# Moving the split of two output-projection weight jobs from the Pool engine to the Scalar and Vector engines

A Trainium2 kernel in raw Bass, reviewed for correctness before it was run.

## The reference

~~~python
import math
import jax, jax.numpy as jnp
from jax import lax
import numpy as np
D_MODEL = 1024
BATCH = 1
SEQ = 512
DEPTH = 1
D_MIX = 2 * D_MODEL
SSD_INNER = D_MIX // 2
SSD_HEAD_DIM = 64
SSD_HEADS = SSD_INNER // SSD_HEAD_DIM
SSD_GROUPS = 2
SSD_HEADS_PER_GROUP = SSD_HEADS // SSD_GROUPS
SSD_STATE = 128
CONV_WIDTH = 4
CONV_DIM = SSD_INNER + 2 * SSD_GROUPS * SSD_STATE
CHUNK = 128
POOL_WINDOWS = (2, 4, 8, 16)
POOL_WIDTH = D_MIX - SSD_INNER
POOL_GROUP_DIM = POOL_WIDTH // len(POOL_WINDOWS)
IN_PROJ_DIM = SSD_INNER + CONV_DIM + SSD_HEADS + POOL_WIDTH
MEM_LEN = 256
XATTN_HEADS = 4
XATTN_HEAD_DIM = D_MODEL // XATTN_HEADS
D_FF = int(math.ceil((8 * D_MODEL / 3) / 256) * 256)
EPS = 1e-6
def rmsnorm(x, g):
    xf = x.astype(jnp.float32)
    y = xf * lax.rsqrt(jnp.mean(xf * xf, axis=-1, keepdims=True) + EPS)
    return (y * g.astype(jnp.float32)).astype(x.dtype)
def causal_depthwise_conv(u, w, b):
    k, c = w.shape
    out = lax.conv_general_dilated(
        u, w[:, None, :].astype(u.dtype), window_strides=(1,), padding=[(k - 1, 0)],
        dimension_numbers=("NWC", "WIO", "NWC"), feature_group_count=c)
    return out + b.astype(u.dtype)
def ssd_chunked(xs, dt, a, bm, cm):
    bsz, s, _, p = xs.shape
    nc = s // CHUNK
    g, hg, n = SSD_GROUPS, SSD_HEADS_PER_GROUP, SSD_STATE
    xc = (xs * dt[..., None]).reshape(bsz, nc, CHUNK, g, hg, p)
    adt = (dt * a).reshape(bsz, nc, CHUNK, g, hg).transpose(0, 3, 4, 1, 2)
    bc = bm.reshape(bsz, nc, CHUNK, g, n)
    cc = cm.reshape(bsz, nc, CHUNK, g, n)
    a_cs = jnp.cumsum(adt, axis=-1)
    causal = jnp.tril(jnp.ones((CHUNK, CHUNK), dtype=bool))
    seg = jnp.exp(jnp.where(causal, a_cs[..., :, None] - a_cs[..., None, :], -jnp.inf))
    cb = jnp.einsum("bclgn,bcsgn->bgcls", cc, bc)
    y_diag = jnp.einsum("bghcls,bcsghp->bclghp", cb[:, :, None] * seg, xc)
    decay_states = jnp.exp(a_cs[..., -1:] - a_cs)
    states = jnp.einsum("bcsgn,bghcs,bcsghp->bcghpn", bc, decay_states, xc)
    chunk_decay = jnp.exp(a_cs[..., -1])
    def step(carry, inp):
        st, dec = inp
        return dec[..., None, None] * carry + st, carry
    init = jnp.zeros((bsz, g, hg, p, n), jnp.float32)
    _, prev = lax.scan(step, init, (jnp.moveaxis(states, 1, 0), jnp.moveaxis(chunk_decay, -1, 0)))
    y_off = jnp.einsum("bclgn,cbghpn,bghcl->bclghp", cc, prev, jnp.exp(a_cs))
    return (y_diag + y_off).reshape(bsz, s, SSD_HEADS, p)
def multi_scale_pool(v, pool_w, pool_scale):
    bsz, s, _ = v.shape
    vg = v.astype(jnp.float32).reshape(bsz, s, len(POOL_WINDOWS), POOL_GROUP_DIM)
    cs0 = jnp.concatenate([jnp.zeros_like(vg[:, :1]), jnp.cumsum(vg, axis=1)], axis=1)
    pos1 = jnp.arange(1, s + 1, dtype=jnp.float32)
    outs = []
    for gi, w in enumerate(POOL_WINDOWS):
        c = cs0[:, :, gi]
        lower = jnp.pad(c[:, :s + 1 - w], ((0, 0), (w - 1, 0), (0, 0)))
        count = jnp.minimum(pos1, float(w))[None, :, None]
        outs.append((c[:, 1:] - lower) / count - vg[:, :, gi])
    d = jnp.stack(outs, axis=2)
    out = jnp.einsum("bsgc,gcd->bsgd", d, pool_w.astype(jnp.float32)).reshape(bsz, s, POOL_WIDTH)
    return (out * pool_scale.astype(jnp.float32)).astype(v.dtype)
def hybrid_mixer(u, w_in, conv_w, conv_b, dt_bias, a_log, d_skip, ssd_norm, pool_w, pool_scale, w_out):
    bsz, s, _ = u.shape
    proj = u @ w_in
    z, xbc, dt_raw, v = jnp.split(
        proj, [SSD_INNER, SSD_INNER + CONV_DIM, SSD_INNER + CONV_DIM + SSD_HEADS], axis=-1)
    xbc = jax.nn.silu(causal_depthwise_conv(xbc, conv_w, conv_b)).astype(jnp.float32)
    xs, bm, cm = jnp.split(xbc, [SSD_INNER, SSD_INNER + SSD_GROUPS * SSD_STATE], axis=-1)
    xs = xs.reshape(bsz, s, SSD_HEADS, SSD_HEAD_DIM)
    bm = bm.reshape(bsz, s, SSD_GROUPS, SSD_STATE)
    cm = cm.reshape(bsz, s, SSD_GROUPS, SSD_STATE)
    dt = jax.nn.softplus(dt_raw.astype(jnp.float32) + dt_bias.astype(jnp.float32))
    a = -jnp.exp(a_log.astype(jnp.float32))
    y = ssd_chunked(xs, dt, a, bm, cm)
    y = y + d_skip.astype(jnp.float32)[:, None] * xs
    y = y.reshape(bsz, s, SSD_INNER) * jax.nn.silu(z.astype(jnp.float32))
    y_ssd = rmsnorm(y, ssd_norm).astype(u.dtype)
    y_pool = multi_scale_pool(v, pool_w, pool_scale)
    return jnp.concatenate([y_ssd, y_pool], axis=-1) @ w_out
def memory_cross_attention(q_in, m_in, w_q, w_kv, w_o):
    bsz, s, _ = q_in.shape
    q = (q_in @ w_q).reshape(bsz, s, XATTN_HEADS, XATTN_HEAD_DIM)
    k, v = jnp.split(m_in @ w_kv, 2, axis=-1)
    k = k.reshape(bsz, -1, XATTN_HEADS, XATTN_HEAD_DIM)
    v = v.reshape(bsz, -1, XATTN_HEADS, XATTN_HEAD_DIM)
    scores = jnp.einsum("bshd,bmhd->bhsm", q.astype(jnp.float32), k.astype(jnp.float32))
    probs = jax.nn.softmax(scores * (XATTN_HEAD_DIM ** -0.5), axis=-1).astype(v.dtype)
    o = jnp.einsum("bhsm,bmhd->bshd", probs, v).reshape(bsz, s, D_MODEL)
    return o @ w_o
def swiglu(u, w_gate_up, w_down):
    gate, up = jnp.split(u @ w_gate_up, 2, axis=-1)
    return (jax.nn.silu(gate) * up) @ w_down
def first_inputs(seed: int = 0) -> dict:
    key = jax.random.key(seed)
    ks = iter(jax.random.split(key, 32))
    f32 = jnp.float32
    def nrm(shape, fan_in):
        return jax.random.normal(next(ks), shape, f32) * (fan_in ** -0.5)
    def gain(shape):
        return 1.0 + 0.02 * jax.random.normal(next(ks), shape, f32)
    L = DEPTH
    x = jax.random.normal(next(ks), (BATCH, SEQ, D_MODEL), f32)
    mem = jax.random.normal(next(ks), (BATCH, MEM_LEN, D_MODEL), f32)
    dt0 = jnp.exp(jax.random.uniform(next(ks), (L, SSD_HEADS), f32, math.log(1e-3), math.log(1e-1)))
    dt_bias = dt0 + jnp.log(-jnp.expm1(-dt0))
    a_log = jnp.log(jax.random.uniform(next(ks), (L, SSD_HEADS), f32, 1.0, 16.0))
    return {
        "x": x,
        "mem": mem,
        "mix_norm": gain((L, D_MODEL)),
        "w_in": nrm((L, D_MODEL, IN_PROJ_DIM), D_MODEL),
        "conv_w": nrm((L, CONV_WIDTH, CONV_DIM), CONV_WIDTH),
        "conv_b": 0.02 * jax.random.normal(next(ks), (L, CONV_DIM), f32),
        "dt_bias": dt_bias,
        "a_log": a_log,
        "d_skip": gain((L, SSD_HEADS)),
        "ssd_norm": gain((L, SSD_INNER)),
        "pool_w": nrm((L, len(POOL_WINDOWS), POOL_GROUP_DIM, POOL_GROUP_DIM), POOL_GROUP_DIM),
        "pool_scale": gain((L, POOL_WIDTH)),
        "w_out_mix": nrm((L, D_MIX, D_MODEL), D_MIX),
        "xattn_norm": gain((L, D_MODEL)),
        "mem_norm": gain((L, D_MODEL)),
        "w_q": nrm((L, D_MODEL, D_MODEL), D_MODEL),
        "w_kv": nrm((L, D_MODEL, 2 * D_MODEL), D_MODEL),
        "w_o": nrm((L, D_MODEL, D_MODEL), D_MODEL),
        "ffn_norm": gain((L, D_MODEL)),
        "w_gate_up": nrm((L, D_MODEL, 2 * D_FF), D_MODEL),
        "w_down": nrm((L, D_FF, D_MODEL), D_FF),
        "final_norm": gain((D_MODEL,)),
    }
def first_block(x, mem, mix_norm, w_in, conv_w, conv_b, dt_bias, a_log, d_skip, ssd_norm,
              pool_w, pool_scale, w_out_mix, xattn_norm, mem_norm, w_q, w_kv, w_o,
              ffn_norm, w_gate_up, w_down, final_norm):
    h = x
    for l in range(DEPTH):
        h = h + hybrid_mixer(rmsnorm(h, mix_norm[l]), w_in[l], conv_w[l], conv_b[l], dt_bias[l],
                             a_log[l], d_skip[l], ssd_norm[l], pool_w[l], pool_scale[l], w_out_mix[l])
        h = h + memory_cross_attention(rmsnorm(h, xattn_norm[l]), rmsnorm(mem, mem_norm[l]),
                                       w_q[l], w_kv[l], w_o[l])
        h = h + swiglu(rmsnorm(h, ffn_norm[l]), w_gate_up[l], w_down[l])
    return rmsnorm(h, final_norm)
DEPTH_2 = 2
CHUNK_2 = 64
Q_BLOCK = 128
N_MIXERS = 2
HEAD_DIM = 128
N_MEM = 256
MEM_HEADS = 4
MEM_WIDTH = MEM_HEADS * HEAD_DIM
MIX_WIDTH = 2 * D_MODEL
CONV_WIDTH_2 = MIX_WIDTH - MEM_WIDTH
CONV_KERNEL = 31
ATT_HEADS = (MIX_WIDTH - MEM_WIDTH) // HEAD_DIM
ATT_WIDTH = ATT_HEADS * HEAD_DIM
IDX_HEADS = 8
IDX_DIM = 64
TOPK_MAX = 256
ALPHA = (2 * DEPTH_2) ** 0.25
BETA = (8 * DEPTH_2) ** -0.25
LN_EPS = 1e-5
NEG = -1e30
A_SIZES = (2 * CONV_WIDTH_2, MEM_WIDTH, MIX_WIDTH)
B_SIZES = (ATT_WIDTH, HEAD_DIM, HEAD_DIM, IDX_HEADS * IDX_DIM, IDX_DIM, IDX_HEADS, MEM_WIDTH, MIX_WIDTH)
A_IN = sum(A_SIZES)
B_IN = sum(B_SIZES)
def split_cols(h, sizes):
    return jnp.split(h, [int(c) for c in np.cumsum(sizes)[:-1]], axis=-1)
def layer_norm(x, g, b):
    xf = x.astype(jnp.float32)
    mu = xf.mean(-1, keepdims=True)
    var = jnp.square(xf - mu).mean(-1, keepdims=True)
    return ((xf - mu) * lax.rsqrt(var + LN_EPS) * g.astype(jnp.float32) + b.astype(jnp.float32)).astype(x.dtype)
def alibi_slopes(n):
    p = 2 ** int(math.floor(math.log2(n)))
    base = [2.0 ** (-8.0 * (i + 1) / p) for i in range(p)]
    extra = [2.0 ** (-4.0 * (2 * i + 1) / p) for i in range(n - p)]
    return jnp.asarray(base + extra, dtype=jnp.float32)
def mem_cross_attention(q, mem_n, w_mkv):
    B, T, _ = q.shape
    k, v = jnp.split(mem_n @ w_mkv, 2, axis=-1)
    q = q.reshape(B, T, MEM_HEADS, HEAD_DIM)
    k = k.reshape(B, -1, MEM_HEADS, HEAD_DIM)
    v = v.reshape(B, -1, MEM_HEADS, HEAD_DIM)
    s = jnp.einsum('bthd,bnhd->bhtn', q, k).astype(jnp.float32) * (HEAD_DIM ** -0.5)
    p = jax.nn.softmax(s, axis=-1).astype(v.dtype)
    return jnp.einsum('bhtn,bnhd->bthd', p, v).reshape(B, T, MEM_WIDTH)
def conformer_conv(u, conv_w, conv_b, g, b):
    a, gl = jnp.split(u, 2, axis=-1)
    h = a * jax.nn.sigmoid(gl)
    h = jnp.pad(h, ((0, 0), (CONV_KERNEL - 1, 0), (0, 0)))
    h = lax.conv_general_dilated(h, conv_w[:, None, :].astype(h.dtype), (1,), 'VALID',
                                 dimension_numbers=('NWC', 'WIO', 'NWC'),
                                 feature_group_count=CONV_WIDTH_2) + conv_b
    return jax.nn.silu(layer_norm(h, g, b))
def dsa_attention(q, k, v, q_idx, k_idx, w_idx):
    B, T = q.shape[:2]
    topk = min(TOPK_MAX, T // 4)
    nb = T // Q_BLOCK
    slopes = alibi_slopes(ATT_HEADS)
    key_chunk = jnp.arange(T, dtype=jnp.int32) // CHUNK_2
    scale = HEAD_DIM ** -0.5
    def to_blocks(a):
        return jnp.moveaxis(a.reshape(B, nb, Q_BLOCK, *a.shape[2:]), 1, 0)
    def block(args):
        qb, qib, wb, start = args
        qpos = start + jnp.arange(Q_BLOCK, dtype=jnp.int32)
        qchunk = qpos // CHUNK_2
        admiss = key_chunk[None, :] <= qchunk[:, None]
        iscore = jax.nn.relu(jnp.einsum('bqhd,bsd->bqhs', qib, k_idx).astype(jnp.float32))
        iscore = jnp.einsum('bqh,bqhs->bqs', wb.astype(jnp.float32), iscore)
        iscore = jnp.where(admiss[None], iscore, NEG)
        _, sel = lax.top_k(iscore, topk)
        valid = key_chunk[sel] <= qchunk[None, :, None]
        kg = jax.vmap(lambda kb, ib: kb[ib])(k, sel)
        vg = jax.vmap(lambda vb, ib: vb[ib])(v, sel)
        dist = jnp.abs(qpos[None, :, None] - sel).astype(jnp.float32)
        logits = jnp.einsum('bqhd,bqkd->bqhk', qb, kg).astype(jnp.float32) * scale
        logits = logits - slopes[None, None, :, None] * dist[:, :, None, :]
        logits = jnp.where(valid[:, :, None, :], logits, NEG)
        p = jax.nn.softmax(logits, axis=-1).astype(vg.dtype)
        return jnp.einsum('bqhk,bqkd->bqhd', p, vg)
    starts = jnp.arange(nb, dtype=jnp.int32) * Q_BLOCK
    out = lax.map(block, (to_blocks(q), to_blocks(q_idx), to_blocks(w_idx), starts))
    return jnp.moveaxis(out, 0, 1).reshape(B, T, ATT_WIDTH)
def second_inputs(seed: int = 0) -> dict:
    key = jax.random.key(seed)
    ks = jax.random.split(key, 24)
    n_a = (DEPTH_2 + 1) // 2
    n_b = DEPTH_2 // 2
    nrm = lambda k, shape, s: jax.random.normal(k, shape, jnp.float32) * s
    return {
        "x": nrm(ks[0], (BATCH, SEQ, D_MODEL), 1.0),
        "mem": nrm(ks[1], (BATCH, N_MEM, D_MODEL), 1.0),
        "mem_ln_g": 1.0 + nrm(ks[2], (D_MODEL,), 0.05),
        "mem_ln_b": nrm(ks[3], (D_MODEL,), 0.01),
        "a_w_in": nrm(ks[4], (n_a, D_MODEL, A_IN), D_MODEL ** -0.5),
        "a_conv_w": nrm(ks[5], (n_a, CONV_KERNEL, CONV_WIDTH_2), CONV_KERNEL ** -0.5),
        "a_conv_b": nrm(ks[6], (n_a, CONV_WIDTH_2), 0.01),
        "a_ln_g": 1.0 + nrm(ks[7], (n_a, CONV_WIDTH_2), 0.05),
        "a_ln_b": nrm(ks[8], (n_a, CONV_WIDTH_2), 0.01),
        "a_w_mkv": nrm(ks[9], (n_a, D_MODEL, 2 * MEM_WIDTH), D_MODEL ** -0.5),
        "a_w_out": nrm(ks[10], (n_a, MIX_WIDTH, D_MODEL), BETA * MIX_WIDTH ** -0.5),
        "a_post_g": 1.0 + nrm(ks[11], (n_a, D_MODEL), 0.05),
        "a_post_b": nrm(ks[12], (n_a, D_MODEL), 0.01),
        "b_w_in": nrm(ks[13], (n_b, D_MODEL, B_IN), D_MODEL ** -0.5),
        "b_w_mkv": nrm(ks[14], (n_b, D_MODEL, 2 * MEM_WIDTH), D_MODEL ** -0.5),
        "b_w_out": nrm(ks[15], (n_b, MIX_WIDTH, D_MODEL), BETA * MIX_WIDTH ** -0.5),
        "b_post_g": 1.0 + nrm(ks[16], (n_b, D_MODEL), 0.05),
        "b_post_b": nrm(ks[17], (n_b, D_MODEL), 0.01),
    }
def second_block(x, mem, mem_ln_g, mem_ln_b, a_w_in, a_conv_w, a_conv_b, a_ln_g, a_ln_b,
              a_w_mkv, a_w_out, a_post_g, a_post_b, b_w_in, b_w_mkv, b_w_out,
              b_post_g, b_post_b):
    B, T, _ = x.shape
    mem_n = layer_norm(mem, mem_ln_g, mem_ln_b)
    for i in range(DEPTH_2):
        j = i // N_MIXERS
        if i % N_MIXERS == 0:
            u, qm, gate = split_cols(x @ a_w_in[j], A_SIZES)
            y_mix = conformer_conv(u, a_conv_w[j], a_conv_b[j], a_ln_g[j], a_ln_b[j])
            w_mkv, w_out, pg, pb = a_w_mkv[j], a_w_out[j], a_post_g[j], a_post_b[j]
        else:
            q, k, v, qi, ki, wi, qm, gate = split_cols(x @ b_w_in[j], B_SIZES)
            y_mix = dsa_attention(q.reshape(B, T, ATT_HEADS, HEAD_DIM), k, v,
                                  qi.reshape(B, T, IDX_HEADS, IDX_DIM), ki, wi)
            w_mkv, w_out, pg, pb = b_w_mkv[j], b_w_out[j], b_post_g[j], b_post_b[j]
        y_mem = mem_cross_attention(qm, mem_n, w_mkv)
        y = jnp.concatenate([y_mix, y_mem], axis=-1) * jax.nn.silu(gate)
        x = layer_norm(ALPHA * x + y @ w_out, pg, pb)
    return x
def setup_inputs(seed=0):
    out = dict(first_inputs(seed))
    for name, value in second_inputs(seed + 1).items():
        if name != "x":
            out[name + "_2"] = value
    return out
def reference(
    x, mem, mix_norm, w_in, conv_w, conv_b, dt_bias, a_log, d_skip, ssd_norm, pool_w,
    pool_scale, w_out_mix, xattn_norm, mem_norm, w_q, w_kv, w_o, ffn_norm, w_gate_up, w_down,
    final_norm, mem_2, mem_ln_g_2, mem_ln_b_2, a_w_in_2, a_conv_w_2, a_conv_b_2, a_ln_g_2,
    a_ln_b_2, a_w_mkv_2, a_w_out_2, a_post_g_2, a_post_b_2, b_w_in_2, b_w_mkv_2, b_w_out_2,
    b_post_g_2, b_post_b_2,
):
    x = first_block(
        x, mem, mix_norm, w_in, conv_w, conv_b, dt_bias, a_log, d_skip, ssd_norm, pool_w,
        pool_scale, w_out_mix, xattn_norm, mem_norm, w_q, w_kv, w_o, ffn_norm, w_gate_up,
        w_down, final_norm,
    )
    return second_block(
        x, mem_2, mem_ln_g_2, mem_ln_b_2, a_w_in_2, a_conv_w_2, a_conv_b_2, a_ln_g_2, a_ln_b_2,
        a_w_mkv_2, a_w_out_2, a_post_g_2, a_post_b_2, b_w_in_2, b_w_mkv_2, b_w_out_2,
        b_post_g_2, b_post_b_2,
    )
_drawn_inputs = setup_inputs
def setup_inputs(seed=0):
    import zlib
    import numpy as np
    out = dict(_drawn_inputs(seed))
    spreads = {}
    factors = {'conv_b': 2.897,
     'd_skip': 5.67,
     'ssd_norm': 4.102,
     'pool_scale': 4.26,
     'xattn_norm': 8.0,
     'mem_norm': 8.0,
     'ffn_norm': 3.824,
     'mem_2': 3.003,
     'mem_ln_g_2': 8.0,
     'mem_ln_b_2': 8.0,
     'a_conv_b_2': 8.0,
     'a_ln_g_2': 5.576,
     'a_ln_b_2': 8.0,
     'a_w_mkv_2': 3.614,
     'a_post_b_2': 4.059,
     'b_w_mkv_2': 4.921,
     'b_post_b_2': 5.681}
    for name, (base, spread) in spreads.items():
        noise = np.random.default_rng([zlib.crc32(name.encode()), seed]).standard_normal(out[name].shape)
        drawn = base * np.exp(spread * noise) if base else spread * noise
        out[name] = __import__('jax').numpy.asarray(drawn.astype(out[name].dtype))
    for name, factor in factors.items():
        out[name] = (out[name] * factor).astype(out[name].dtype)
    return out
~~~

## The kernel before

This version passed the check below.

Parts that the change does not touch are left out, as marked.

~~~python
from contextlib import ExitStack
import numpy as np
import concourse.bass as bass
from concourse import mybir
ALU = mybir.AluOpType
ACT = mybir.ActivationFunctionType
AX = mybir.AxisListType
F32 = mybir.dt.float32
F32R = mybir.dt.float32r
P = 128
D = 1024
DT = D // P
T = 512
TT = T // P
MEM = 256
MT = MEM // P
KT = 8
WC = 256
EPS = 1e-6
LN_EPS = 1e-5
SSD_INNER = 1024
HEADS = 16
HD = 64
GROUPS = 2
HPG = HEADS // GROUPS
STATE = 128
CONV_DIM = SSD_INNER + 2 * GROUPS * STATE
XT = CONV_DIM // P
XS = SSD_INNER // P
CHUNKS = T // P
WINDOWS = (2, 4, 8, 16)
PAD = 15
D_FF = 2816
XH_ = 4
Z0, XBC0, DT0, V0 = 0, 1024, 2560, 2576
CW = 1536
CT_ = CW // P
TAPS = 31
MH_ = 4
AH = 12
IH = 8
ID = 64
TOPK = 128
ALPHA = 4 ** 0.25
NEG = -1e30
FAR = 1e34
TAKEN = -3.0e38
SLOPES = [2.0 ** -(i + 1) for i in range(8)] + [2.0 ** (-0.5 * (2 * i + 1)) for i in range(4)]
# ... lines 49 to 54 left out
FF_CHUNKS = [8, 8, 6]
GLU_1 = 10
CONV_DVE = [0, 2, 4, 6, 8, 5, 7, 9, 10, 11]
Y_FIRST = [12, 13, 14, 15, 0, 1, 2, 3]
CONV_POOL = [1, 3]
JOBS, N_JOBS = plan(
# ... lines 61 to 69 left out
SLOT_UNITS = [[(0, 0)], [(1, 0)], [(0, 1), (1, 1)], [(2, 0)], [(0, 2), (1, 2)], [(2, 1)], [(2, 2)], [(3, 0)], [(3, 1)], [(3, 2)]]
N_SLOTS = len(SLOT_UNITS) + 3
UNITS = [x for s in SLOT_UNITS for x in s]
SLOT_OF = [n for n, s in enumerate(SLOT_UNITS) for _ in s]
# ... lines 74 to 81 left out
TASKS, N_TASKS = plan(
# ... lines 83 to 100 left out
TAPS_AFTER = taps_after()
CONV_FROM, CONV_TO = TASKS["ms0_0"], TASKS["a_mean"]
BANK, BEFORE, CONV_BEFORE = [], [], []
# ... lines 104 to 115 left out
PARAM_SETS = [
# ... lines 117 to 123 left out
SET_ROWS = [sum(r for _, _, r in s) for s in PARAM_SETS]
COL = {}
# ... lines 126 to 130 left out
N_COLS = _c
def program(nc, A, out):
    with ExitStack() as ctx:
        def sem(name):
            return ctx.enter_context(nc.semaphore(name))
        top = [nc.sbuf_base + 31 & ~31]
        ctx.enter_context(nc.sbuf_tensor("sbuf_map", [P, (nc.sbuf_usable_end - top[0]) // 4 - 16], F32))
# ... lines 138 to 145 left out
        KB = 1024
# ... lines 147 to 181 left out
        ROW = PAD + T + 1
# ... lines 183 to 217 left out
        HP = TAPS - 1
# ... lines 219 to 236 left out
        W_OF = [(qb + 1) * P for qb in range(TT)]
        M_AT = [0, P, 3 * P, 6 * P]
        mask = at("mask", [P, 10 * P], rY + 38 * KB)
        I_AT = [None, 0, 2 * P, 5 * P]
# ... lines 241 to 275 left out
        g_bank = ctx.enter_context(nc.psum_tensor("g_bank", [P, 4, T], F32))
        t_bank = ctx.enter_context(nc.psum_tensor("t_bank", [P, 4, T], F32))
# ... lines 278 to 291 left out
        sq_ready, sq_used = sem("sq_ready"), sem("sq_used")
        std_ready = sem("std_ready")
        nt_ready, nhi_ready, nlo_ready = sem("nt_ready"), sem("nhi_ready"), sem("nlo_ready")
        k1_ready, v1_ready = sem("k1_ready"), sem("v1_ready")
        pads = sem("pads")
        raw_ready = sem("raw_ready")
        conv_ready, silu_ready = sem("conv_ready"), sem("silu_ready")
        xs_ready = sem("xs_ready")
        dtx, sp_e, sp_l, adt_ready = sem("dtx"), sem("sp_e"), sem("sp_l"), sem("adt_ready")
        ac_ready, ac_exp, small_ready = sem("ac_ready"), sem("ac_exp"), sem("small_ready")
        d_hi, d_lo, d_ready, pool_group = sem("d_hi"), sem("d_lo"), sem("d_ready"), sem("pool_group")
        mvar_root, m2_t = sem("mvar_root"), sem("m2_t")
        yp_hi, yp_lo = sem("yp_hi"), sem("yp_lo")
        zs_ready = sem("zs_ready")
        diff_ready, seg_ready, m_ready = sem("diff_ready"), sem("seg_ready"), sem("m_ready")
        cb_ready = sem("cb_ready")
        xdt_ready, prev_ready, prev_used = sem("xdt_ready"), sem("prev_ready"), sem("prev_used")
        y_ready, ysq_ready, yr_ready, yn_ready = sem("y_ready"), sem("ysq_ready"), sem("yr_ready"), sem("yn_ready")
        ys_hi, ys_lo = sem("ys_hi"), sem("ys_lo")
        h_done = sem("h_done")
        q_ready, mx_ready, e_ready, p_ready, pT_ready = sem("q_ready"), sem("mx_ready"), sem("e_ready"), sem("p_ready"), sem("pT_ready")
        o_hi, o_lo = sem("o_hi"), sem("o_lo")
        mem2_n, m2_hi, m2_lo, mvar = sem("mem2_n"), sem("m2_hi"), sem("m2_lo"), sem("mvar")
        sg_ready, ga_ready, ff_hi, ff_lo = sem("sg_ready"), sem("ga_ready"), sem("ff_hi"), sem("ff_lo")
        kv_ready, kv_moved, gs_ready = sem("kv_ready"), sem("kv_moved"), sem("gs_ready")
        out_done = [sem("out_done0"), sem("out_done1")]
        kb_used = sem("kb_used")
        glu_s, conv_done, pads_a = sem("glu_s"), sem("conv_done"), sem("pads_a")
        glu_done, a_hi, tap_chain, pconv_done = sem("glu_done"), sem("a_hi"), sem("tap_chain"), sem("pconv_done")
        a_prod = sem("a_prod")
        qm_ready, gate_ready = sem("qm_ready"), sem("gate_ready")
        mm_max, mm_exp, mm_prob, mm_pT, mm_o = sem("mm_max"), sem("mm_exp"), sem("mm_prob"), sem("mm_pT"), sem("mm_o")
        mean_ready, cent_ready, csq_ready, csq_used = sem("mean_ready"), sem("cent_ready"), sem("csq_ready"), sem("csq_used")
        root_ready = sem("root_ready")
        cn_ready, cs_ready, yf_ready, yf_hi, yf_lo = sem("cn_ready"), sem("cs_ready"), sem("yf_ready"), sem("yf_hi"), sem("yf_lo")
        b_in, dist_ready, qi_ready = sem("b_in"), sem("dist_ready"), sem("qi_ready")
        relu_ready, acc_done = sem("relu_ready"), sem("acc_done")
        um_ready, ue_ready, up_ready, uT_ready, uo_ready = sem("um_ready"), sem("ue_ready"), sem("up_ready"), sem("uT_ready"), sem("uo_ready")
        on_ready, fin_ready = sem("on_ready"), sem("fin_ready")
        col = {n: (lambda c: (lambda k: cols[:, c + k:c + k + 1]))(c) for n, c in COL.items()}
        def w_cols(name, c0, k0=0):
            w = A[name][0]
            return lambda c: w[k0 * P:(k0 + KT) * P, bass.ds(c0 + c, WC)].rearrange("(k p) c -> p k c", p=P)
        block = ctx.enter_context(nc.Block())
        @block.sync
        def _(sp):
            def slot_free(j):
                sp.wait_ge(w_split, j - 1)
            def load(j, par, src, kt=KT, c=(0, WC)):
                h = kt // 2
                for a, b in ((0, h), (h, kt)):
                    sp.dma_start(w_raw[:, par, a:b, c[0]:c[1]], src[:, a:b, :]).then_inc(w_loaded[par], 16)
            def stream(base, n, src, step=WC):
                def one(j, par, c, wait=True):
                    if wait:
                        slot_free(j)
                    load(j, par, src(c))
                if base < 2 or n < 4:
                    for i in range(n):
                        one(base + i, (base + i) % 2, i * step, base + i >= 2)
                    return
# ... lines 353 to 399 left out
            for c, n in enumerate(FF_CHUNKS):
                gu = A["w_gate_up"][0].rearrange("(k p) c -> p k c", p=P)
                base = JOBS[f"gu{c}"]
                with sp.Fori(0, n // 2) as t:
                    for i in range(2):
                        par = (base + i) % 2
                        slot_free(t * 2 + (base + i))
                        for h in range(2):
                            src = gu[:, :, bass.ds(t * (2 * P) + (h * D_FF + (f0 + i) * P), P)]
                            sp.dma_start(w_raw[:, par, :, h * P:(h + 1) * P], src).then_inc(w_loaded[par], 16)
                base = JOBS[f"down{c}"]
                dn = A["w_down"][0][f0 * P:(f0 + n) * P, :].rearrange("(k p) c -> p k c", p=P)
# ... lines 412 to 420 left out
            with sp.Fori(0, GLU_1 // 2) as t:
                for i in range(2):
                    par = (base + i) % 2
                    slot_free(t * 2 + (base + i))
                    for h in range(2):
                        sp.dma_start(w_raw[:, par, :, h * P:(h + 1) * P], aw[:, :, bass.ds(t * (2 * P) + (h * CW + i * P), P)]).then_inc(w_loaded[par], 16)
            stream(JOBS["a_qm"], 2, w_cols("a_w_in_2", 2 * CW))
            for i in range(GLU_1, CT_):
                j = JOBS["a_glu2"] + i - GLU_1
                slot_free(j)
                for h in range(2):
                    c = h * CW + i * P
                    sp.dma_start(w_raw[:, j % 2, :, h * P:(h + 1) * P], aw[:, :, c:c + P]).then_inc(w_loaded[j % 2], 16)
            g0 = 2 * CW + MH_ * P
            stream(JOBS["a_gate"], 2, w_cols("a_w_in_2", g0 + CT_ * P))
            stream(JOBS["a_gate"] + 2, 6, w_cols("a_w_in_2", g0))
            def out_halves(base, w):
                for i in range(4):
                    j = base + i
                    slot_free(j)
                    for h, r0 in enumerate((AH, 0)):
                        src = w[r0 * P:(r0 + 4) * P, i * WC:(i + 1) * WC].rearrange("(k p) c -> p k c", p=P)
                        sp.dma_start(w_raw[:, j % 2, 4 * h:4 * h + 4, :], src).then_inc(w_loaded[j % 2], 16)
            out_halves(JOBS["a_out"], A["a_w_out_2"][0])
            stream(JOBS["a_out"] + 4, 4, w_cols("a_w_out_2", 0, 4))
# ... lines 446 to 449 left out
            for n, (c0, src, w) in enumerate(((0, int(o[1]), P), (P, int(o[4]), ID), (P + ID, int(o[4]), ID))):
                sp.dma_start(w_raw[:, j % 2, :, c0:c0 + w], bw[:, :, src:src + w]).then_inc(w_loaded[j % 2], 16)
            j = JOBS["b_v"]
            slot_free(j)
            for n, (c0, src, w) in enumerate(((0, int(o[2]), P), (P, int(o[5]), IH))):
                sp.dma_start(w_raw[:, j % 2, :, c0:c0 + w], bw[:, :, src:src + w]).then_inc(w_loaded[j % 2], 16)
            stream(JOBS["b_qi"], 2, w_cols("b_w_in_2", int(o[3])))
            stream(JOBS["b_qm"], 2, w_cols("b_w_in_2", int(o[6])))
# ... lines 458 to 469 left out
        def _(pool):
            pool_n = [0]
            def link(ins):
                pool_n[0] += 1
                ins.then_inc(pool_chain, 1)
                pool.wait_ge(pool_chain, pool_n[0])
            link(nc.gpsimd.memset(ident[:], 0.0))
            link(nc.gpsimd.affine_select(out=ident[:], in_=ident[:], compare_op=ALU.not_equal, fill=1.0, base=0,
# ... lines 478 to 488 left out
            def split(par):
                nc.gpsimd.tensor_scalar(w_hi[:, par], w_raw[:, par], 1.0, 0.0, ALU.mult, ALU.add).then_inc(pool_chain, 1)
            n0 = pool_n[0]
            def job(j, par, loads, used):
                pool.wait_ge(w_loaded[par], loads)
                if used is not None:
                    pool.wait_ge(w_used, used)
                    pool.nop().then_inc(w_taken, 1)
                split(par)
                pool.wait_ge(pool_chain, j + (n0 + 1))
                for q in range(4):
                    s = slice(2 * q, 2 * q + 2)
                    last = nc.gpsimd.tensor_tensor(w_lo[:, par, s], w_raw[:, par, s], w_hi[:, par, s].bitcast(F32), ALU.subtract)
                last.then_inc(w_split, 1)
            for j in range(2):
                job(j, j, 32, None)
# ... lines 505 to 508 left out
            with pool.Fori(1, a0 // 2 + 1) as t:
                for i in range(2):
                    job(t * 2 + i, i, t * 32 + 32, t * 2 + (i - 1))
            def rest(j, par):
                pool.wait_ge(a_hi, j - a0 - 1)
                for q in range(4):
                    s = slice(2 * q, 2 * q + 2)
                    last = nc.gpsimd.tensor_tensor(w_lo[:, par, s], w_raw[:, par, s], w_hi[:, par, s].bitcast(F32), ALU.subtract)
                last.then_inc(w_split, 1)
            def tap(n):
                tile, k = CONV_POOL[n // TAPS], n % TAPS
                pool.wait_ge(a_prod, n + 1)
                if k in (0, 2):
                    return
                p, acc_k = prod[n % 4], pacc[k // 2 if k < 4 else k % 2]
                if k in (1, 3):
                    if k == 1 and n > TAPS:
                        pool.wait_ge(pconv_done, n // TAPS)
                    nc.gpsimd.tensor_tensor(acc_k[:], prod[(n - 1) % 4][:], p[:], ALU.add).then_inc(tap_chain, 2)
                    return
                pool.wait_ge(tap_chain, n - 1)
                nc.gpsimd.tensor_tensor(acc_k[:], acc_k[:], p[:], ALU.add).then_inc(tap_chain, 1)
                if k == TAPS - 1:
                    pool.wait_ge(tap_chain, n + 1)
                    nc.gpsimd.tensor_tensor(hc[:, tile, HP:HP + T], pacc[0][:], pacc[1][:], ALU.add).then_inc(pconv_done, 1)
            for j in range(a0 + 2, a1):
                rest(j, j % 2)
                for n in TAPS_AFTER[j - a0]:
                    tap(n)
            pool.nop().then_inc(pool_chain, a1 - a0 - 2)
            with pool.Fori(a1 // 2, odd // 2) as t:
                for i in range(2):
                    job(t * 2 + i, i, t * 32 + 32, t * 2 + (i - 1))
            pool.wait_ge(mm_o, TT)
            nc.gpsimd.iota(dist_i[:], pattern=[[-1, T]], base=T - P, channel_multiplier=1).then_inc(dist_ready, 1)
            with pool.Fori(odd // 2, N_JOBS // 2) as t:
                for i in range(2):
                    job(t * 2 + i, i, t * 32 + (32 + 16 * (i == 0)), t * 2 + (i - 1))
        @block.tensor
        def _(pe):
            def slot(j, par, free):
                pe.wait_ge(w_split, j + 1)
                if free is not None:
                    pe.wait_ge(g_free[par], free)
            def products_T(par, hi, lo, kt=KT, n=T, k0=0, x0=0, pair=None):
                pair = par if pair is None else pair
                for f in range(2):
                    for k in range(kt):
                        ws = slice(f * P, (f + 1) * P)
                        for q, (ww, xx) in enumerate(((w_hi, hi), (w_hi, lo), (w_lo, hi))):
                            xk = xx(x0 + k) if callable(xx) else xx[:, x0 + k, 0:n]
                            last = nc.tensor.matmul(g_bank[:, 2 * pair + f, 0:n], ww[:, par, k0 + k, ws], xk,
                                                    start=(k == 0 and q == 0), stop=(k == kt - 1 and q == 2))
                return last
            def products_as_ready(j, hi, lo, wait, kt=KT, k0=0):
                par = j % 2
                slot(j, par, j // 2)
                for k in range(kt):
                    wait(k)
                    for f in range(2):
                        ws = slice(f * P, (f + 1) * P)
                        for q, (ww, xx) in enumerate(((w_hi, hi), (w_hi, lo), (w_lo, hi))):
                            last = nc.tensor.matmul(g_bank[:, 2 * par + f, :], ww[:, par, k, ws], xx[:, k0 + k, :],
                                                    start=(k == 0 and q == 0), stop=(k == kt - 1 and q == 2))
                last.then_inc(w_used, 1)
            def products_nat(par, hi, lo, mt, n=WC):
                for m in range(mt):
# ... lines 576 to 581 left out
            def jobs(base, n, work):
                def one(j, par, free):
                    slot(j, par, free)
                    work(par).then_inc(w_used, 1)
                if base < 2 or n < 4:
                    for i in range(n):
# ... lines 588 to 699 left out
            pe.wait_ge(yp_lo, 8)
            pe.nop().then_inc(w_used, 1)
            for c in range(CHUNKS):
                pe.wait_ge(xdt_ready, c + 1)
# ... lines 704 to 854 left out
            def out_first(base, parts, lo0):
# ... lines 856 to 858 left out
                for k in range(KT):
                    pe.wait_ge(yf_lo, lo0 + k + 1)
                    for f in range(2):
                        ws = slice(f * P, (f + 1) * P)
                        for q, (ww, xx) in enumerate(((w_hi, hi), (w_hi, lo), (w_lo, hi))):
                            last = nc.tensor.matmul(g_bank[:, 2 * (base % 2) + f, :], ww[:, base % 2, k, ws], xx(k),
                                                    start=(k == 0 and q == 0), stop=(k == KT - 1 and q == 2))
                last.then_inc(w_used, 1)
                jobs(base + 1, 3, lambda par: products_T(par, hi, lo))
            out_first(JOBS["a_out"], a_parts, 0)
            products_as_ready(JOBS["a_out"] + 4, x_hi, x_lo, lambda k: pe.wait_ge(yf_lo, 8 + k + 1))
            jobs(JOBS["a_out"] + 5, 3, lambda par: products_T(par, x_hi, x_lo))
            def layer_norm_stats(name, layer):
# ... lines 872 to 947 left out
        def _(act):
# ... lines 949 to 972 left out
            def evac_pair(j, dst):
                act.wait_ge(w_used, j + 1)
            act.wait_ge(in_mem1, 16)
            act.wait_ge(in_small, 16 * sum(len(s) for s in PARAM_SETS))
# ... lines 977 to 1007 left out
            for i in range(4):
                norm_hi(0, 2 * i)
                norm_hi(0, 2 * i + 1)
                j = JOBS["kv1_k"] + i
                act.wait_ge(w_used, j + 1)
                copy(k1[:, 2 * i:2 * i + 2, :], g_bank[:, 2 * (j % 2):2 * (j % 2) + 2, 0:MEM]).then_inc(g_free[j % 2], 1)
            for i in range(4):
                j = JOBS["kv1_v"] + i
                act.wait_ge(w_used, j + 1)
                link(copy(v1[:, :, i * WC:(i + 1) * WC], g_bank[:, 2 * (j % 2), :].rearrange("p (m c) -> p m c", m=MT)))
                act.nop().then_inc(g_free[j % 2], 1)
# ... lines 1019 to 1022 left out
            def raw_pair(i, base):
                j = base + i
                act.wait_ge(w_used, j + 1)
                for f in range(2):
                    r = raw_n[0]
# ... lines 1028 to 1091 left out
            for i in range(4):
                if i == 2:
                    decay(0)
                j = JOBS["z"] + i
                act.wait_ge(w_used, j + 1)
                for b in range(2):
                    ins = nc.scalar.activation(zs[:, 2 * b:2 * b + 2, i * WC:(i + 1) * WC],
# ... lines 1099 to 1148 left out
            def kv_evac(j, values, i, k_, v_):
                act.wait_ge(w_used, j + 1)
                if values:
                    link(copy(v_[:, :, i * WC:(i + 1) * WC], g_bank[:, 2 * (j % 2), :].rearrange("p (m c) -> p m c", m=MT)))
# ... lines 1153 to 1212 left out
            def weights_hi(j):
                if j < a1:
                    act.wait_ge(w_loaded[j % 2], 32 * (j // 2 + 1))
                    nc.scalar.activation(w_hi[:, j % 2], w_raw[:, j % 2], ACT.Copy).then_inc(a_hi, 1)
            def tap_products(j):
                if j < a1:
# ... lines 1219 to 1232 left out
            def glu_sigmoid(j, i):
                act.wait_ge(w_used, j + 1)
                nc.scalar.activation(nring[:, i % 2, :], g_bank[:, 2 * (j % 2) + 1, :], ACT.Sigmoid).then_inc(glu_s, 1)
            for i in range(GLU_1):
# ... lines 1237 to 1239 left out
            def qm_evac(layer, i, base):
                j = base + i
                act.wait_ge(w_used, j + 1)
                link(copy(qmT[:, 2 * i:2 * i + 2, :], g_bank[:, 2 * (j % 2):2 * (j % 2) + 2, :]))
                act.nop().then_inc(g_free[j % 2], 1)
                act.nop().then_inc(qm_ready, 1)
            def gate_evac(j, tile):
                act.wait_ge(w_used, j + 1)
                link(nc.scalar.activation(gates[:, tile:tile + 2, :], g_bank[:, 2 * (j % 2):2 * (j % 2) + 2, :], ACT.Silu))
                act.nop().then_inc(g_free[j % 2], 1)
# ... lines 1250 to 1303 left out
                b = ready(i)
                link(copy(mean[:], b, 1.0 / width))
                act.nop().then_inc(t_free[BANK[i]], 1)
                act.nop().then_inc(mean_ready, 1)
            def centred_squares(src, n, base, used0):
                for k in range(n):
                    act.wait_ge(cent_ready, base + k + 1)
                    if k >= 2:
                        act.wait_ge(csq_used, used0 + k - 1)
                    nc.scalar.activation(nring[:, k % 2, :], src(k), ACT.Square).then_inc(csq_ready, 1)
            def root_of(task, width):
                i = TASKS[task]
                b = ready(i)
                link(nc.scalar.activation(rstd[:], b, ACT.Sqrt, bias=eps[:, 1:2], scale=1.0 / width))
                act.nop().then_inc(t_free[BANK[i]], 1)
                act.nop().then_inc(root_ready, 1)
            def y_hi_part_a(n, k):
                act.wait_ge(yf_ready, n + 1)
                copy(a_parts(k)[0], a_product(k)).then_inc(yf_hi, 1)
            mean_of("a_mean", CW)
            for k in range(CT_):
                act.wait_ge(cent_ready, k + 1)
                if k >= len(sqa):
                    act.wait_ge(csq_used, k - len(sqa) + 1)
                nc.scalar.activation(sqa[k % len(sqa)], hc[:, k, HP:HP + T], ACT.Square).then_inc(csq_ready, 1)
                if k == len(sqa) - 1:
                    for n in range(MH_):
                        y_hi_part_a(n, AH + n)
            root_of("a_var", CW)
            gate_evac(JOBS["a_gate"] + 7, 10)
            for k in range(CT_):
                act.wait_ge(cn_ready, k + 1)
                nc.scalar.activation(hc[:, k, HP:HP + T], hc[:, k, HP:HP + T], ACT.Silu, bias=col["a_ln_b"](k),
                                     scale=col["a_ln_g"](k)).then_inc(cs_ready, 1)
                if k:
                    y_hi_part_a(4 + k - 1, k - 1)
            y_hi_part_a(4 + CT_ - 1, CT_ - 1)
            def layer_norm(name, layer, last_norm):
                mean_of(f"mean_{name}", D)
                centred_squares(lambda k: hT[:, k, :], DT, CT_ + DT * layer, (CT_ - 1) + (DT - 1) * layer)
                root_of(f"var_{name}", D)
                for k in range(DT):
                    act.wait_ge(nt_ready, (2 + layer) * DT + k + 1)
                    if last_norm:
                        nc.scalar.activation(hT[:, k, :], hT[:, k, :], ACT.Identity, bias=col["b_post_b"](k)).then_inc(fin_ready, 1)
                    else:
                        nc.scalar.activation(x_hi[:, k, :], hT[:, k, :], ACT.Identity, bias=col["a_post_b"](k)).then_inc(nhi_ready, 1)
            layer_norm("a", 0, False)
            j = JOBS["b_k"]
            act.wait_ge(w_used, j + 1)
            copy(kB[:], g_bank[:, 2 * (j % 2), :])
            link(copy(kiT[:], g_bank[:, 2 * (j % 2) + 1, :]))
            act.nop().then_inc(g_free[j % 2], 1)
            act.nop().then_inc(b_in, 1)
            j = JOBS["b_v"]
            act.wait_ge(w_used, j + 1)
            g = g_bank[:, 2 * (j % 2):2 * (j % 2) + 2, :].rearrange("p b (m c) -> p (b m) c", c=WC)
            copy(vB[:], g[:, :, 0:P])
            link(copy(wi[:], g[:, :, P:P + IH]))
            act.nop().then_inc(g_free[j % 2], 1)
            act.nop().then_inc(b_in, 2)
            def relus(g):
                for i in range(4 * g, 4 * g + 4):
                    qb = 1 + i // IH
                    r = TASKS[f"idx{g}"] + i % 4
                    b = ready(r)
                    if i >= 2:
                        act.wait_ge(acc_done, i - 1)
# ... lines 1372 to 1374 left out
            def q_evac(n):
                j = JOBS["b_q"] + n
                act.wait_ge(w_used, j + 1)
                for f in range(2):
                    h = 2 * n + f
# ... lines 1380 to 1406 left out
            for n in range(2):
                j = JOBS["b_qi"] + n
                act.wait_ge(w_used, j + 1)
                link(copy(qiT[:, 2 * n:2 * n + 2, :], g_bank[:, 2 * (j % 2):2 * (j % 2) + 2, :]))
                act.nop().then_inc(g_free[j % 2], 1)
# ... lines 1412 to 1419 left out
            for n in range(N_SLOTS):
# ... lines 1421 to 1440 left out
                if n < 8:
                    mem_late(1, n + 1)
            act.wait_ge(w_used, JOBS["b_gate"] + 8)
            for k in range(4, AH):
                y_hi_part(4 + k, k)
# ... lines 1446 to 1455 left out
        def _(dve):
# ... lines 1457 to 1481 left out
            def add_to_residual(base, n=4):
                for i in range(n):
                    j = base + i
                    dve.wait_ge(w_used, j + 1)
                    for f in range(2):
                        k = 2 * i + f
# ... lines 1488 to 1503 left out
            def rms_lo(base, k):
                dve.wait_ge(nhi_ready, base + k + 1)
                v.tensor_tensor(x_lo[:, k, :], nring[:, k % 2, :], x_hi[:, k, :].bitcast(F32), ALU.subtract).then_inc(nlo_ready, 1)
            dve.wait_ge(mem1_sq, 1)
            link(v.reciprocal(mstat[:, 4:6], mstat[:, 2:4]))
# ... lines 1509 to 1539 left out
            j = JOBS["dt"]
            dve.wait_ge(w_used, j + 1)
            g = g_bank[:, 2 * (j % 2):2 * (j % 2) + 2, :].rearrange("p b (m c) -> p (b m) c", c=WC)[:, :, 0:HEADS]
            done(v.tensor_tensor(t3[:], g, bc[:, 0:1, :].to_broadcast([P, CHUNKS, HEADS]), ALU.add), g_free[j % 2])
# ... lines 1544 to 1555 left out
            def window(i):
                w = WINDOWS[i]
                for f in range(2):
# ... lines 1559 to 1572 left out
                    v.tensor_tensor(a[:, 0:16], a[:, 0:16], r[:, 0:16], ALU.subtract)
                    v.scalar_tensor_tensor(a[:, 16:T], a[:, 16:T], 1.0 / w, r[:, 16:T], ALU.mult, ALU.subtract).then_inc(d_ready, 1)
                for f in range(2):
                    k = 2 * i + f
                    dve.wait_ge(d_hi, k + 1)
                    v.tensor_tensor(y_lo[:, k, :], acc[:, f, PAD:PAD + T], y_hi[:, k, :].bitcast(F32), ALU.subtract).then_inc(d_lo, 1)
                dve.wait_ge(d_lo, 2 * i + 2)
            def bcast(t, c, n):
# ... lines 1581 to 1630 left out
            for c in range(CHUNKS):
# ... lines 1632 to 1674 left out
                j = JOBS["wo_pool"] + c
                dve.wait_ge(w_used, j + 1)
                for f in range(2):
                    k = 2 * c + f
# ... lines 1679 to 1704 left out
            for m in range(MT):
                v.tensor_scalar(mem2[:, m, :], mem2[:, m, :], mstat[:, 40 + 2 * m:41 + 2 * m], mstat[:, 54 + m:55 + m],
                                ALU.subtract, ALU.mult).then_inc(mem2_n, 1)
            def m2_lo_part(k):
                dve.wait_ge(m2_hi, k + 1)
                v.tensor_tensor(m_lo[:, k, :], m2ring[:, k % 2, :], m_hi[:, k, :].bitcast(F32), ALU.subtract).then_inc(m2_lo, 1)
            for k in range(DT):
                r = TASKS["mem2"] + k // 2
# ... lines 1713 to 1720 left out
            def residual_and_lo(base, nth, gain, hi, lo):
                for i in range(4):
                    j = base + i
                    dve.wait_ge(w_used, j + 1)
                    for f in range(2):
                        k = 2 * i + f
# ... lines 1727 to 1731 left out
                    for k in (2 * i, 2 * i + 1):
                        dve.wait_ge(nhi_ready, nth * DT + k + 1)
                        v.scalar_tensor_tensor(lo[:, k, :], hT[:, k, :], gain(k), hi[:, k, :].bitcast(F32),
                                               ALU.mult, ALU.subtract).then_inc(nlo_ready, 1)
            residual_and_lo(JOBS["wo_ssd"], 1, col["xattn_norm"], y_hi, y_lo)
            dve.wait_ge(std_ready, 2)
            link(v.reciprocal(rstd[:], rstd[:]))
            for i in range(4):
                j = JOBS["q1"] + i
                dve.wait_ge(w_used, j + 1)
                for f in range(2):
                    ins = v.tensor_tensor(qT[:, 2 * i + f, :], g_bank[:, 2 * (j % 2) + f, :], rstd[:], ALU.mult)
# ... lines 1744 to 1775 left out
            for c, n in enumerate(FF_CHUNKS):
                with loop(n // 2, 4) as t:
                    for i in range(2):
                        par = (JOBS[f"gu{c}"] + i) % 2
                        tile = t * 2 + (f0 + i + 1)
                        dve.wait_ge(w_used, t * 2 + (JOBS[f"gu{c}"] + i + 1))
                        v.tensor_tensor(gs[:, i, :], g_bank[:, 2 * par, :], rstd[:], ALU.mult).then_inc(gs_ready, 1)
                        done(v.tensor_tensor(us[:, i, :], g_bank[:, 2 * par + 1, :], rstd[:], ALU.mult), g_free[par])
# ... lines 1784 to 1786 left out
                        d = bass.ds(t * 2 + i, 1)
                        v.tensor_tensor(y_lo[:, d, :], ga[:, i:i + 1, :], y_hi[:, d, :].bitcast(F32), ALU.subtract).then_inc(ff_lo, 1)
                f0 += n
                add_to_residual(JOBS[f"down{c}"])
            def final_lo(k):
                dve.wait_ge(nhi_ready, 3 * DT + k + 1)
                v.tensor_tensor(x_lo[:, k, :], hT[:, k, :], x_hi[:, k, :].bitcast(F32), ALU.subtract).then_inc(nlo_ready, 1)
            dve.wait_ge(std_ready, 4)
            link(v.reciprocal(rstd[:], rstd[:]))
# ... lines 1796 to 1854 left out
                    taps(tile, 4, 11)
                    mem_prob(0, i)
                    gated(GLU_1, 0)
                    taps(tile, 11, 27)
                    gated(GLU_1 + 1, 1)
                    taps(tile, 27, TAPS)
                    continue
                mem_max(0, i)
                taps(tile, 0, 7)
                mem_prob(0, i)
                taps(tile, 7, TAPS)
            for b in range(2):
                dve.nop().then_inc(t_free[2 + b], 1)
            dve.wait_ge(mean_ready, 1)
            for k in range(CT_):
                c = hc[:, k, HP:HP + T]
                v.tensor_tensor(c, c, mean[:], ALU.subtract).then_inc(cent_ready, 1)
            def y_product_a(k):
                a = a_product(k)
                v.tensor_tensor(a, a, gates[:, k, :], ALU.mult).then_inc(yf_ready, 1)
            def y_rest_a(n, k):
                dve.wait_ge(yf_hi, n + 1)
                hi, lo = a_parts(k)
                v.tensor_tensor(lo, a_product(k), hi.bitcast(F32), ALU.subtract).then_inc(yf_lo, 1)
            dve.wait_ge(mm_o, TT)
            dve.wait_ge(gate_ready, 2)
            for k in range(AH, 16):
                y_product_a(k)
            for k in range(MH_):
                y_rest_a(k, AH + k)
            dve.wait_ge(root_ready, 1)
            link(v.reciprocal(rstd[:], rstd[:]))
            for k in range(CT_ + 2):
                if k < CT_:
                    c = hc[:, k, HP:HP + T]
                    v.tensor_tensor(c, c, rstd[:], ALU.mult).then_inc(cn_ready, 1)
                if 1 <= k < CT_ + 1:
                    dve.wait_ge(cs_ready, k)
                    dve.wait_ge(gate_ready, 4 + 2 * ((k - 1) // 4))
                    y_product_a(k - 1)
                if k >= 2:
                    y_rest_a(4 + k - 2, k - 2)
            def add_out(base):
                for half in range(2):
                    for i in range(4):
                        j = base + 4 * half + i
                        dve.wait_ge(w_used, j + 1)
                        for f in range(2):
                            k = 2 * i + f
                            ins = v.scalar_tensor_tensor(hT[:, k, :], hT[:, k, :], 1.0 if half else ALPHA,
                                                         g_bank[:, 2 * (j % 2) + f, :], ALU.mult, ALU.add)
                            if f == 0:
                                ins.then_inc(h_done, 1)
                            else:
                                done(ins, h_done, g_free[j % 2])
            def layer_norm(layer, gain, bias, last_norm):
                dve.wait_ge(mean_ready, 2 + layer)
                for k in range(DT):
                    v.tensor_tensor(hT[:, k, :], hT[:, k, :], mean[:], ALU.subtract).then_inc(cent_ready, 1)
                dve.wait_ge(root_ready, 2 + layer)
                link(v.reciprocal(rstd[:], rstd[:]))
                def lo_part(k):
                    dve.wait_ge(nhi_ready, 4 * DT + k + 1)
                    v.scalar_tensor_tensor(x_lo[:, k, :], hT[:, k, :], bias(k), x_hi[:, k, :].bitcast(F32),
                                           ALU.add, ALU.subtract).then_inc(nlo_ready, 1)
                for k in range(DT):
                    v.scalar_tensor_tensor(hT[:, k, :], hT[:, k, :], gain(k), rstd[:], ALU.mult, ALU.mult).then_inc(nt_ready, 1)
                    if k and not last_norm:
                        lo_part(k - 1)
                if not last_norm:
                    lo_part(DT - 1)
                    dve.wait_ge(nlo_ready, 5 * DT)
                    for k in range(DT):
# ... lines 1928 to 1982 left out
            def y_rest(n, k):
                dve.wait_ge(yf_hi, 16 + n + 1)
                hi, lo = y_parts(k)
                v.tensor_tensor(lo, gates[:, k, :], hi.bitcast(F32), ALU.subtract).then_inc(yf_lo, 1)
            accumulate(0)
            accumulate(1)
# ... lines 1989 to 2031 left out
_NAMES = ["x", "mem", "mix_norm", "w_in", "conv_w", "conv_b", "dt_bias", "a_log", "d_skip", "ssd_norm", "pool_w",
# ... lines 2033 to 2036 left out
def kernel(**inputs):
# ... lines 2038 to 2041 left out
    for name in _NAMES:
        arrays[name] = np.ascontiguousarray(inputs[name])
        aps[name] = nc.dram_tensor(name, arrays[name].shape, F32, kind="ExternalInput").ap()
    out = nc.dram_tensor("out", (1, T, D), F32, kind="ExternalOutput").ap()
# ... lines 2046 to 2049 left out
~~~

## The change

In the first layer's output projection the Pool engine splits each streamed weight block into a rounded high part and a residual low part, and it paces the matmuls there. The change gives two of those blocks, the third and fourth jobs of `a_out`, to other engines: ScalarE rounds the high part and VectorE subtracts to get the low part, in between their layer-norm tail work. Pool splits the first two blocks outside its loop, waits until `w_split` shows that all four are done, advances `pool_chain` for the two it skipped, and resumes its loop two trips later. A new semaphore `out_hi` hands the high part from ScalarE to VectorE.

~~~diff
--- before.py
+++ after.py
@@ -318,8 +318,9 @@
         kb_used = sem("kb_used")
         glu_s, conv_done, pads_a = sem("glu_s"), sem("conv_done"), sem("pads_a")
         glu_done, a_hi, tap_chain, pconv_done = sem("glu_done"), sem("a_hi"), sem("tap_chain"), sem("pconv_done")
         a_prod = sem("a_prod")
+        out_hi = sem("out_hi")
         qm_ready, gate_ready = sem("qm_ready"), sem("gate_ready")
         mm_max, mm_exp, mm_prob, mm_pT, mm_o = sem("mm_max"), sem("mm_exp"), sem("mm_prob"), sem("mm_pT"), sem("mm_o")
         mean_ready, cent_ready, csq_ready, csq_used = sem("mean_ready"), sem("cent_ready"), sem("csq_ready"), sem("csq_used")
         root_ready = sem("root_ready")
@@ -535,9 +536,13 @@
                 rest(j, j % 2)
                 for n in TAPS_AFTER[j - a0]:
                     tap(n)
             pool.nop().then_inc(pool_chain, a1 - a0 - 2)
-            with pool.Fori(a1 // 2, odd // 2) as t:
+            for i in range(2):
+                job(a1 + i, i, 32 * (a1 // 2) + 32, a1 + i - 1)
+            pool.wait_ge(w_split, a1 + 4)
+            pool.nop().then_inc(pool_chain, 2)
+            with pool.Fori(a1 // 2 + 2, odd // 2) as t:
                 for i in range(2):
                     job(t * 2 + i, i, t * 32 + 32, t * 2 + (i - 1))
             pool.wait_ge(mm_o, TT)
             nc.gpsimd.iota(dist_i[:], pattern=[[-1, T]], base=T - P, channel_multiplier=1).then_inc(dist_ready, 1)
@@ -1330,15 +1335,23 @@
                     for n in range(MH_):
                         y_hi_part_a(n, AH + n)
             root_of("a_var", CW)
             gate_evac(JOBS["a_gate"] + 7, 10)
+            def out_weights_hi(i):
+                j = JOBS["a_out"] + i
+                act.wait_ge(w_loaded[j % 2], 32 * (j // 2 + 1))
+                act.wait_ge(w_used, j - 1)
+                nc.scalar.activation(w_hi[:, j % 2], w_raw[:, j % 2], ACT.Copy).then_inc(out_hi, 1)
             for k in range(CT_):
+                if k == 8:
+                    out_weights_hi(2)
                 act.wait_ge(cn_ready, k + 1)
                 nc.scalar.activation(hc[:, k, HP:HP + T], hc[:, k, HP:HP + T], ACT.Silu, bias=col["a_ln_b"](k),
                                      scale=col["a_ln_g"](k)).then_inc(cs_ready, 1)
                 if k:
                     y_hi_part_a(4 + k - 1, k - 1)
             y_hi_part_a(4 + CT_ - 1, CT_ - 1)
+            out_weights_hi(3)
             def layer_norm(name, layer, last_norm):
                 mean_of(f"mean_{name}", D)
                 centred_squares(lambda k: hT[:, k, :], DT, CT_ + DT * layer, (CT_ - 1) + (DT - 1) * layer)
                 root_of(f"var_{name}", D)
@@ -1881,8 +1894,15 @@
             for k in range(AH, 16):
                 y_product_a(k)
             for k in range(MH_):
                 y_rest_a(k, AH + k)
+            def out_weights_lo(i):
+                j = JOBS["a_out"] + i
+                dve.wait_ge(out_hi, i - 1)
+                for q in range(4):
+                    s = slice(2 * q, 2 * q + 2)
+                    last = v.tensor_tensor(w_lo[:, j % 2, s], w_raw[:, j % 2, s], w_hi[:, j % 2, s].bitcast(F32), ALU.subtract)
+                last.then_inc(w_split, 1)
             dve.wait_ge(root_ready, 1)
             link(v.reciprocal(rstd[:], rstd[:]))
             for k in range(CT_ + 2):
                 if k < CT_:
@@ -1893,8 +1913,11 @@
                     dve.wait_ge(gate_ready, 4 + 2 * ((k - 1) // 4))
                     y_product_a(k - 1)
                 if k >= 2:
                     y_rest_a(4 + k - 2, k - 2)
+                if k == 9:
+                    out_weights_lo(2)
+            out_weights_lo(3)
             def add_out(base):
                 for half in range(2):
                     for i in range(4):
                         j = base + 4 * half + i
~~~

## The check

The check is the build for the chip, then a run in the instruction-level simulator with its race detector on. The run must end, and the outputs must be finite and agree with the reference within bounds. The ways it can end:

A. it passes
B. a data race: two accesses to the same memory (SBUF, PSUM or DRAM) that nothing orders, a PSUM bank conflict among them
C. a semaphore race: a wait that different increments can meet, or an increment or clear that is not ordered with a wait and can change what the wait sees
D. deadlock or hang: instructions wait on each other for ever, whether the build finds the cycle, the simulator stops, or the run times out
E. NaN or inf turns up in an output or on the way
F. wrong values: finite, but they differ from the reference by more than the check allows
G. a read of memory that was never written or still holds another tile's data, or an access out of bounds
H. the build refuses the kernel: no space, an operand or instruction that the hardware rules do not allow, or a check of the builder such as low-precision accumulation
I. the chip stops the program with an error

## The review, before the run

Write a for `JOBS["a_out"]`. The code is consistent only if a1 = a, and a is even.

**Pool counts.** `job(a1 + i, i, 32 * (a1 // 2) + 32, a1 + i - 1)` matches the old trip t = a1//2. After it `pool_chain` is n0+a+2. The nop adds 2, so job a+4 brings it to n0+a+5, which is what it waits for. The Fori resumes at job a+4. Safe.

`w_taken` loses two increments. Its readers are not shown, but `rest` already skipped it without compensation, so late waits on it are unlikely.

**`w_hi`, `w_lo`, `w_raw` for a+2.** ScalarE waits on `w_loaded[0]` (two DMAs of 16 per job, so 32 per job) and on `w_used >= a+1`, so PE has finished job a on this parity. Pool's reads for job a precede that through `w_split`. VectorE waits `out_hi >= 1`. SP reloads the slot for a+4 only at `w_split >= a+3`. The intended order is sound.

**Deadlock.** ScalarE at k == 8 needs PE to finish job a, which needs `yf_lo >= 8`. VectorE supplies that at k = 5 from `yf_hi = 8`, which ScalarE produces at k = 4. VectorE at k == 9 waits for `out_hi = 1`, issued before ScalarE's k = 8 activation.

For a+3, `w_used >= a+2` needs job a+1 on the other bank pair, whose last user was evacuated by `gate_evac(JOBS["a_gate"] + 7, 10)` before the loop. `add_out` comes after `out_weights_lo(3)`, but neither job a nor job a+1 needs it. No cycle.

**Numerics and rules.** The ScalarE `ACT.Copy` into `w_hi` repeats `weights_hi`. VectorE residuals written as `v.tensor_tensor(lo, ..., hi.bitcast(F32), ALU.subtract)` already exist. All operands start at partition 0. Safe.

**`w_split`, the least trusted place.** Pool was its only incrementer in the code shown, so value j+1 always meant that job j was split. Now VectorE also increments it with `last.then_inc(w_split, 1)`. Three orderings matter:

- Pool's later increments follow VectorE's, through `pool.wait_ge(w_split, a1 + 4)`. Closed.
- VectorE's increment for a+3 follows its own for a+2. Closed.
- VectorE's increment for a+2 must follow Pool's increment for a+1. Nothing found closes this.

Trace the third. `out_weights_lo(2)` waits only on `out_hi >= 1`. `out_weights_hi(2)` waits for the load of a+2, and SP issued that load after `slot_free(a+2)`, which is `w_split >= a+1`. It also waits for `w_used >= a+1`, meaning job a, and PE entered job a at `w_split >= a+1`. Both chains reach back to Pool's job a and no further. The other waits on that path (`cs_ready`, `gate_ready`, `root_ready`, `yf_hi`) do not depend on Pool's job a+1 either.

So when `w_split` is a+1, the step to a+2 may come from Pool's job a+1 or from VectorE's job a+2. Two waits use exactly that value. PE's `slot` for job a+1 does `pe.wait_ge(w_split, j + 1)`. SP's `slot_free(a+3)` does `sp.wait_ge(w_split, j - 1)` before overwriting `w_raw` parity 1. If VectorE came first, PE could read an unsplit parity 1, and SP could overwrite raw data Pool has yet to read.

In the likely timing Pool finishes a+1 early, because it can start once the last gate job is used, while VectorE waits for all of PE's job a. Values would then be right. A detector that demands ordering still sees two unordered increments able to meet one wait. A `w_split >= a+2` wait before ScalarE's or VectorE's work on a+2 would have closed it.

Chances: A 21%, B 6%, C 64%, D 4%, E 1%, F 2%, G 1%, H 1%, I 0%.

Forecast: C

## The result

The version failed with a semaphore race.

~~~text
SemaphoreRace: DVE (I-13554) increments semaphore 108:w_split from 106 to 107 and is not ordered after SP (I-818)'s wait for it >= 106, which can be met by Pool (I-1419) (incremented it to 106) and also by this update: on hardware the wait may pass after either.
~~~

## The repair

A later version passed the same check. Against the failing version:

~~~diff
--- before.py
+++ after.py
@@ -1892,18 +1892,19 @@
             dve.wait_ge(mm_o, TT)
             dve.wait_ge(gate_ready, 2)
             for k in range(AH, 16):
                 y_product_a(k)
             for k in range(MH_):
                 y_rest_a(k, AH + k)
             def out_weights_lo(i):
                 j = JOBS["a_out"] + i
                 dve.wait_ge(out_hi, i - 1)
+                dve.wait_ge(w_split, j)
                 for q in range(4):
                     s = slice(2 * q, 2 * q + 2)
                     last = v.tensor_tensor(w_lo[:, j % 2, s], w_raw[:, j % 2, s], w_hi[:, j % 2, s].bitcast(F32), ALU.subtract)
                 last.then_inc(w_split, 1)
             dve.wait_ge(root_ready, 1)
             link(v.reciprocal(rstd[:], rstd[:]))
             for k in range(CT_ + 2):
                 if k < CT_:
                     c = hc[:, k, HP:HP + T]
~~~

## Why

**The lines.** In the code shown, only Pool raised `w_split` before the change, once per job in job order. The value j + 1 therefore meant that job j was split. The change adds VectorE as a second incrementer with `last.then_inc(w_split, 1)` in `out_weights_lo`. Nothing there makes VectorE's first increment come after Pool's increment for the preceding job.

**The numbers.** One increment per job fixes the names in the message. Pool's increment to 106 belongs to job 105. VectorE's step from 106 to 107 directly follows a Pool step, so it is the first of its two, `out_weights_lo(2)`. That makes its job 106, and `JOBS["a_out"]` is 104. This is even, as the parities in `job(a1 + i, i, ...)` require if a1 equals it.

SP's wait for 106 comes from `sp.wait_ge(w_split, j - 1)` with j = 107, the last trip of `out_halves`.

**What ordered VectorE.** `dve.wait_ge(out_hi, i - 1)` needs ScalarE's `out_weights_hi(2)`. That waits for two things:

- The load of job 106, which SP issued after `w_split` reached 105.
- `act.wait_ge(w_used, j - 1)`, which is 105 and means that PE has finished job 104. PE entered job 104 at `w_split` 105, if the lines left out of `out_first` call `slot` as the other jobs do.

Both chains lead back to Pool's split of job 104 and no further. Pool's split of job 105 and VectorE's split of job 106 are unordered.

With `w_split` at 105, either engine may make the step to 106. In the reported run Pool made it, and VectorE went to 107. The checker objects because the SP wait could also have been met by VectorE's update. PE's `pe.wait_ge(w_split, j + 1)` for job 105 uses the same value. The message names only SP's wait.

**The repair.** `dve.wait_ge(w_split, j)` in `out_weights_lo` waits for 106 when i is 2. Only Pool's job 105 can then bring the count to 106, because VectorE cannot increment before that and Pool's next increments wait behind `pool.wait_ge(w_split, a1 + 4)`. The value again says which jobs are split, for SP's wait and PE's wait alike. This is a cure, since the order in which the jobs count is now enforced.

For i equal to 3 the same line waits for 107, which VectorE's own earlier increment makes. By reading, it adds no ordering between engines there. A repair confined to i equal to 2 was not run.

**Lines with no part in it.** The `pool_chain` correction, the later start of Pool's `Fori`, the ScalarE copy into `w_hi` and the subtraction itself are unchanged in the passing version.

**What stays open.** The definition of a1 is left out, so its equality with `JOBS["a_out"]` is inferred. It is not shown whether PE's wait would have been reported on its own. The same wait placed on ScalarE before its copy should also order the increments; not run.

## On a chip

It could do harm, since the Trainium skill's "Trainium Architecture — The Big Picture" page describes engines as independent processors that synchronise only through semaphores. By the code, if VectorE counted job 106 before Pool finished job 105, SP could reload `w_raw` parity 1 under Pool's reads, and PE could use `w_hi` and `w_lo` of parity 1 before the split was done. That needs Pool to lag behind PE's whole job 104. In the simulator run Pool came first, and nothing shown measures this on a chip.

## The review in hindsight

The review was right in both letter and place. The deciding step was to take `w_split` as a count shared by two producers and list the three orderings it needs, then follow each to a line. For the third it wrote "Both chains reach back to Pool's job a and no further", which fits the message: VectorE's increment is not ordered after the SP wait that it could have met.

It named both waits that use the ambiguous value. One of them, `slot_free(a+3)`, is the SP wait in the message: 107 minus 1 is 106.

It also separated likely timing from enforced order. It expected Pool to be early and the values to be right, and did not let that settle the question. On the order the run agrees, since Pool did make the step to 106; the message says nothing of the values.

The cure it proposed, a wait for `w_split >= a+2` before the work on that job, is the repair's line for i equal to 2. No real flaw shows in the steps that led to the forecast.

## What to carry to other kernels

When work moves to another engine and that engine takes over increments of a counting semaphore that rises by 1 per job, a count short of the full total says which items are done only if the increments beyond it are ordered after those it counts, across engines too. At each handover, in both directions, find the line that makes the new producer's first increment wait for the old producer's last. Here the return to Pool had such a line and the handover to VectorE did not. Trace the new producer's waits back to the exact increment before its own, because a chain that ends one job earlier leaves one value with two possible causes.
